# A change to a kernel

A Trainium2 kernel in raw Bass. Each change is traced through the code before it is run; then its result is given, and at the end why.

## The inputs

From the reference program:

~~~python
D_MODEL = 2048
BATCH = 1
SEQ = 128
DEPTH = 1
DEC_BATCH = 1
DEC_SEQ = 256
PAST_LEN = 128
GRID_W = 64
D_MIX = D_MODEL
GLA_WIDTH = D_MIX // 2
GLA_HEADS = 4
GLA_DV = GLA_WIDTH // GLA_HEADS
GLA_DK = GLA_DV // 2
GLA_KDIM = GLA_HEADS * GLA_DK
GLA_RANK = 16
GLA_TAU = 16.0
GLA_CHUNK = 64
HY_WIDTH = D_MIX - GLA_WIDTH
HY_ORDER = 2
HY_SHORT = 3
HY_BANDS = 16
HY_PE_DIM = 1 + 2 * HY_BANDS
HY_FILTER_HIDDEN = 64
HY_TARGET = 1e-2
HY_FAST_PCT = 0.3
HY_SLOW_PCT = 1.5
N_GROUPS = 4
EXP_PER_GROUP = 4
N_EXPERTS = N_GROUPS * EXP_PER_GROUP
TOP_K_IN_GROUP = 2
D_EXPERT = D_MODEL // 4
N_IN_COLS = 2 * GLA_KDIM + 2 * GLA_WIDTH + 2 * GLA_RANK + (HY_ORDER + 1) * HY_WIDTH
EPS = 1e-6
kernel_name = 'hybrid_gla_hyena_hmoe_diffusion_step'
~~~

The reference program's inputs, by name, type and shape:

~~~text
x_prompt: float32 [1, 128, 2048]
x_sample: float32 [1, 256, 2048]
c: float32 [1, 2048]
state_gla_fwd: float32 [1, 1, 4, 128, 256]
state_gla_bwd: float32 [1, 1, 4, 128, 256]
c_ctx: float32 [2048]
w_ada: float32 [1, 2048, 12288]
b_ada: float32 [1, 12288]
g_pre_mix: float32 [1, 2048]
g_post_mix: float32 [1, 2048]
g_pre_ffn: float32 [1, 2048]
g_post_ffn: float32 [1, 2048]
w_in: float32 [1, 2048, 6176]
w_dec_f: float32 [1, 16, 512]
b_dec_f: float32 [1, 512]
w_dec_b: float32 [1, 16, 512]
b_dec_b: float32 [1, 512]
g_gla: float32 [1, 256]
hy_conv_w: float32 [1, 3, 3072]
hy_conv_b: float32 [1, 3072]
hy_w1: float32 [1, 33, 64]
hy_b1: float32 [1, 64]
hy_w2: float32 [1, 64, 64]
hy_b2: float32 [1, 64]
hy_w3: float32 [1, 64, 4096]
hy_freq: float32 [1, 64]
hy_bias: float32 [1, 2, 1024]
g_hy: float32 [1, 1024]
w_out: float32 [1, 2048, 2048]
w_router_grp: float32 [1, 2048, 4]
b_router_grp: float32 [1, 4]
w_router_exp: float32 [1, 2048, 16]
b_router_exp: float32 [1, 16]
w_exp_gate: float32 [1, 16, 2048, 512]
w_exp_up: float32 [1, 16, 2048, 512]
w_exp_down: float32 [1, 16, 512, 2048]
~~~

## The kernel

This version passes the check below. Parts that the changes do not touch are left out, as marked.

~~~python
import math
from contextlib import ExitStack
import numpy as np
import concourse.bass as bass
from concourse import mybir
F32 = mybir.dt.float32
I32 = mybir.dt.int32
ALU = mybir.AluOpType
ACT = mybir.ActivationFunctionType
AX = mybir.AxisListType
P = 128
D = 2048
KT = D // P
SEQ, DEC = 128, 256
NT = (SEQ + DEC) // P
TOK = NT * P
COND = [0, 1, 1]
# ... lines 18 to 22 left out
HALF = HYW // 2
BANDS, HID = 16, 64
PE_DIM = 1 + 2 * BANDS
NG, EPG = 4, 4
NE = NG * EPG
DE = 512
EPS = 1e-6
NCOL = 512
COL_Q, COL_K, COL_V, COL_G = 0, 512, 1024, 2048
COL_LR, COL_HY = 3072, 3104
SLOT = 4096
RING = 3
BLK = 64
MAXB = NE + (2 * TOK - 2) // BLK
# ... lines 37 to 46 left out
def shape_constants():
    ident = np.eye(P, dtype=np.float32)
    tri = np.triu(np.ones((P, P), np.float32), 1)
    sel = np.zeros((P, 2, P), np.float32)
# ... lines 51 to 53 left out
    total = np.zeros((P, 32), np.float32)
    for j in range(4):
        total[32 * j + np.arange(NG + NE), np.arange(NG + NE)] = 1
    rows = np.concatenate([np.arange(BLK) - BLK, BLK * np.arange(MAXB + 2), BLK * np.arange(TOK // BLK) + 0.5,
                           np.full(MAXB + 1, TOK / P)])
# ... lines 59 to 65 stand in the diff
    masks[:, 0] = same & (i[:, None] <= i[None, :])
    masks[:, 1] = same & (i[:, None] >= i[None, :])
# ... lines 68 to 83 left out
    return dict(k_base=base, k_masks=masks, k_dft=dft.astype(np.float32).reshape(P, -1), k_pe=pe, k_decay=decay)
N_ROWS = BLK + MAXB + 2 + TOK // BLK + MAXB + 1
# ... lines 86 to 88 left out
    def op(self, ins, sem=None):
        sem = self.step if sem is None else sem
        ins.then_inc(sem, 1)
        self.n[sem.name] = self.n.get(sem.name, 0) + 1
        self.last = (sem, self.n[sem.name])
    def sync(self):
        self.e.wait_ge(*self.last)
ARENA = 26624
MIX = 6144
AT_ARENA = RING * SLOT
# ... lines 99 to 104 left out
def build(nc, T):
    ctx = ExitStack()
    with ctx:
        def sb(name, shape, dt=F32):
            return ctx.enter_context(nc.sbuf_tensor("s_" + name, shape, dt))
        sems = {}
        def S(name):
            if name not in sems:
                sems[name] = ctx.enter_context(nc.semaphore(name))
            return sems[name]
        mem = sb("mem", [P, MEM])
        ring_mem = mem[:, 0:AT_ARENA]
        arena = mem[:, AT_ARENA:AT_HT]
# ... lines 118 to 130 stand in the diff
        decs = sb("decs", [P, 2, HEADS, NCH])
        wpair = sb("wpair", [P, 2, NT])
# ... lines 133 to 136 left out
        ident, tri = base[:, 0:P], base[:, P:2 * P]
        sel = base[:, 2 * P:4 * P].rearrange("p (c m) -> p c m", c=2)
        total = base[:, 4 * P:4 * P + 32]
        at_row = 4 * P + 32
        pos_row = base[:, at_row:at_row + BLK]
        blk_row = base[:, at_row + BLK:at_row + BLK + MAXB + 2]
        over_row = base[:, at_row + BLK + MAXB + 2:at_row + BLK + MAXB + 2 + TOK // BLK]
# ... lines 144 to 149 stand in the diff
            assert start + n <= ARENA, (start, n)
            v = arena[0:rows, start:start + n]
            if len(shape) == 1:
                return v
            names = "abcde"[:len(shape)]
            sizes = dict(zip(names, shape))
            return v.rearrange(f"p ({' '.join(names)}) -> p {' '.join(names)}", **sizes)
        x_sb = region(2 * MIX, NT, D)
        y_sb = region(3 * MIX, NT, D)
        h_tm = region(0, NT, D)
        w1s = region(24576, HID, rows=PE_DIM)
# ... lines 161 to 167 stand in the diff
        wlr = region(21504, KT, 2 * RANK)
        wdec = region(22016, 2, NCOL)
# ... lines 170 to 192 left out
        biasr = region(25600, HALF)
        def at(start, *shape, rows=P):
# ... lines 195 to 200 stand in the diff
        rT = hdn[:, :]
        def small(*shape):
# ... lines 203 to 236 left out
        y_dram = nc.dram_tensor("y_slots", [Y_ROWS + 1, D], F32).ap()
        gate_dram = nc.dram_tensor("gate_rows", [2, D], F32).ap()
        prompt_gate = nc.dram_tensor("prompt_gate", [1, D], F32).ap()
        x_rows = [T["x_prompt"][0], T["x_sample"][0, 0:P], T["x_sample"][0, P:2 * P]]
        out_rows = [T["y_prompt"][0], T["y_sample"][0, 0:P], T["y_sample"][0, P:2 * P]]
        uses, used = {}, {b: [] for b in range(8)}
# ... lines 243 to 245 left out
        def wait_read(eng, reader, key):
            eng.wait_ge(S(f"free_{reader}{uses[key][0]}"), nth_read(reader, key))
        def take(pe, bank, key, readers=("dve",)):
            assert key not in uses, key
            if used[bank]:
                for r in uses[used[bank][-1]][1]:
                    wait_read(pe, r, used[bank][-1])
            uses[key] = (bank, readers, len(used[bank]) + 1)
            used[bank].append(key)
        def filled(key):
            return S(f"full{uses[key][0]}")
        def read(eng, key):
            bank, _, nth = uses[key]
            eng.wait_ge(S(f"full{bank}"), nth)
            return bank
        def freed(reader, key):
            return S(f"free_{reader}{uses[key][0]}")
        loads, released = [], []
        def slot_view(slot):
# ... lines 265 to 271 stand in the diff
            return slot_view(slot).rearrange("p (k n) -> p k n", k=8)
        def slot_done(ins, key=None):
            if key is None:
                n = 1 + sum(s is S("ring_used") for s, _ in released)
                ins.then_inc(S("ring_used"), 1)
                released.append((S("ring_used"), n))
            else:
                ins.then_inc(filled(key), 1)
                released.append((filled(key), uses[key][2]))
        def w_block(w, row0, col0):
            return w[row0:row0 + 8 * P, col0:col0 + NCOL].rearrange("(k p) n -> p k n", p=P)
        w_ada, w_in, w_out = T["w_ada"][0], T["w_in"][0], T["w_out"][0]
# ... lines 284 to 297 stand in the diff
        def piece_src(n):
            q, a, b = chunk_place(n // PIECES)
            rows = n % PIECES * 2 * P
            cols = q * D + 2 * a * NCOL
            return w_ada[rows:rows + 2 * P, cols:cols + 2 * NCOL].rearrange("(k p) (j c) -> p k j c", p=P, c=NCOL)[
                :, :, :, b * 256:(b + 1) * 256]
# ... lines 304 to 310 stand in the diff
            return mem[:, at_:at_ + 2 * NCOL].rearrange("p (c n) -> p c n", c=2)
        def chunk_key(m):
# ... lines 313 to 316 left out
        @block.tensor
# ... lines 318 to 332 stand in the diff
                take(pe, bank, key)
                pe.wait_ge(S("chunk_ready"), m + 1)
                for c in range(2):
                    for j in range(2):
                        r = 32 * (2 * a + j)
                        mi = mm(ps[r:r + 32, bank, b * 256:(b + 1) * 256], one_col[:, c, :],
# ... lines 339 to 384 stand in the diff
                v = next_slot(pe, w_block(w, kh * 8 * P, col0))
                for m_ in range(n):
                    bk = f"{key}_{m_}"
                    if kh == 0:
                        take(pe, banks[m_], bk, readers)
                    if m_ == 2 and between:
# ... lines 391 to 398 stand in the diff
                        else:
                            m = mm(ps[:, banks[m_], :], hT[:, kk, m_ * P:(m_ + 1) * P], v[:, k, :],
                                   start=(kk == 0), stop=(kk == KT - 1))
                        if k == 7 and (m_ < n - 1 or kh == 0):
                            if kh == 1:
                                m.then_inc(filled(bk), 1)
# ... lines 405 to 411 left out
                if (key, kh) in ADA_SUMS:
                    ada_sum(ADA_SUMS[key, kh])
# ... lines 414 to 420 stand in the diff
                j = k % 4
                m = mm(ps[32 * j:32 * j + 32, 4, 0:TOK], wlr[:, k, :], hT[:, k, :], start=(k < 4), stop=(k >= KT - 4),
                       skip_group_check=True)
            m.then_inc(filled("lr"), 1)
            wait_read(pe, "act", "lr")
            pe.wait_ge(S("in_dec"), 128)
            for d in range(2):
                for h in range(HEADS):
                    take(pe, 4 + h % 2, f"la{d}{h}", ("act", "dve"))
                    mm(ps[:, 4 + h % 2, 0:TOK], wdec[:, d, h * DK:(h + 1) * DK], lrT,
                       start=True, stop=True).then_inc(filled(f"la{d}{h}"), 1)
# ... lines 432 to 434 left out
            for d in range(2):
                pe.wait_ge(S("ks_ready"), d + 1)
                for t in range(NT):
# ... lines 438 to 440 left out
                    m.then_inc(filled(f"ks{d}{t}"), 1)
# ... lines 442 to 478 left out
            def gla_head(h):
                yield from gla_updates(h)
                gla_scores(h, 0)
                yield
                for t in range(NT):
                    if t + 1 < NT:
                        gla_scores(h, t + 1)
                    gla_output(h, t)
                    yield
# ... lines 488 to 571 left out
            def turn_y(g, banks):
                pe.wait_ge(*((S("ygla_ready"), NT * HEADS), (S("yhy_ready"), NT))[g])
                for kt in range(8):
                    bank = banks[kt % 2]
                    take(pe, bank, f"yT{g}{kt}", ("act",))
                    for t in range(NT):
                        src = gtm[:, t, kt * P:(kt + 1) * P] if g == 0 else \
                            z2[:, t, kt // 4, (kt % 4) * P:(kt % 4 + 1) * P]
                        toks = slice(t * P, (t + 1) * P) if g == 0 or t == 0 else slice(SEQ + t - 1, TOK, 2)
                        m = tr(ps[:, bank, toks], src, ident)
                    m.then_inc(filled(f"yT{g}{kt}"), 1)
# ... lines 583 to 592 left out
            mod_columns(3, 6)
            out_half(0, 1)
            out_half(1, 1)
            out_half(2, 0)
            out_half(2, 1)
            pe.wait_ge(S("mod_ready"), 3)
            mod_columns(4, 6)
            def turn_h2(t):
                pe.wait_ge(S("x2_scaled"), t + 1)
                for g in range(4):
# ... lines 603 to 606 left out
                    for i in range(4):
                        kt = 4 * g + i
                        m = tr(ps[:, bank, i * P:(i + 1) * P], h_tm[:, t, kt * P:(kt + 1) * P], ident)
                    m.then_inc(filled(key), 1)
            def route(t):
# ... lines 612 to 616 left out
                toks = slice(t * P, (t + 1) * P)
# ... lines 618 to 621 left out
                if t == NT - 1:
                    m.then_inc(filled("routerT"), 1)
# ... lines 624 to 792 left out
            stored_rows(ORDER[2], 4, range(4))
# ... lines 794 to 807 stand in the diff
                pieces[0] += 1
                if n < 4:
                    sp.wait_ge(*released[max(i for i in range(KT) if loads[i][0] == 2)])
                else:
                    sp.wait_ge(S("piece_used"), n - 3)
                v = piece_view(n).rearrange("p k (j c) -> p k j c", j=2)
                for j in range(2):
                    sp.dma_start(v[:, :, j, :], piece_src(n)[:, :, j, :]).then_inc(S(f"piece{n % 4}"), 16)
            for i, (slot, src) in enumerate(loads):
                before = [n for n in range(i) if loads[n][0] == slot]
                if before:
                    sp.wait_ge(*released[before[-1]])
                v = slot_view(slot)
                if len(src.shape) == 3:
# ... lines 822 to 829 stand in the diff
                if j < 4:
                    w = (wu, wg)[j % 2][e].rearrange("(p k) n -> p k n", k=KT)[:, 8 * (j // 2):8 * (j // 2) + 8, :]
# ... lines 832 to 834 left out
                sp.dma_start(weights(e, j), w).then_inc(S(f"w{i}"), 16)
            wait_read(sp, "dve", "c32")
            load_weights(0, 3)
            sp.wait_ge(S("piece_used"), CHUNKS * PIECES)
            load_weights(0, 2)
            for s in (1, 0):
                sp.wait_ge(*released[max(i for i in range(len(loads)) if loads[i][0] == s)])
                load_weights(0, s)
            sp.wait_ge(S("x2_ready"), NT)
            load_weights(0, 4)
            load_weights(1, 1)
            for t in range(NT):
                if t == NT - 1:
                    sp.wait_ge(filled("h223"), uses["h223"][2])
                    load_weights(1, 2)
                wait_read(sp, "act", f"h2{t}3")
                sp.dma_start(h_dram[t * P:(t + 1) * P, :], h_tm[:, t, :]).then_inc(S("h_stored"), 16)
# ... lines 852 to 864 left out
            for n, t in enumerate(ORDER[:2]):
                sp.wait_ge(S("out_ready"), n + 1)
                sp.dma_start(out_rows[t], yga[t][0]).then_inc(S("out_done"), 16)
            for half in range(2):
                c = slice(half * (D // 2), (half + 1) * (D // 2))
                sp.wait_ge(S("out_ready"), half + 3)
                sp.dma_start(out_rows[ORDER[2]][:, c], yga[ORDER[2]][0][:, c]).then_inc(S("out_done"), 16)
            sp.wait_ge(S("out_done"), 16 * (NT + 1))
        @block.gpsimd
        def _(pool):
# ... lines 875 to 887 left out
            g.op(nc.gpsimd.memset(reset[:, :].rearrange("p (c s) -> p c s", s=CHUNK)[:, :, 0:1], 0.0), S("pool_const"))
# ... lines 889 to 898 stand in the diff
                           ).then_inc(S("in_lr"), 16)
            pool.wait_ge(S("wdec_zero"), 1)
            for j in range(4):
                r = 32 * j
                pool.dma_start(wdec[r:r + RANK, 0, :], T["w_dec_f"][0]).then_inc(S("in_dec"), 16)
                pool.dma_start(wdec[r + RANK:r + 2 * RANK, 1, :], T["w_dec_b"][0]).then_inc(S("in_dec"), 16)
            pool.dma_start(masks[:, :, :], T["k_masks"]).then_inc(S("in_masks"), 16)
# ... lines 906 to 912 left out
            for h in range(HEADS):
# ... lines 914 to 917 left out
                for d, name in enumerate(("state_gla_fwd", "state_gla_bwd")):
                    pool.dma_start(Sst[:, d, 2, :], T[name][0, 0, h]).then_inc(S("in_s0"), 16)
                wait_read(pool, "dve", f"upd{h}11")
                for d, name in enumerate(("new_fwd", "new_bwd")):
                    pool.dma_start(T[name][0, 0, h], Sst[:, d, 1, :]).then_inc(S("state_out"), 16)
            for i in range(3):
                rows = slice((NE - 1) * BLK + i * DEC, (NE - 1) * BLK + (i + 1) * DEC)
                pool.dma_start(y_dram[rows, :], T["x_sample"][0]).then_inc(S("y_filled"), 16)
            pool.wait_ge(S("in_base"), 16)
# ... lines 927 to 930 left out
            pool.dma_start(decay, T["k_decay"][:, :, 0:HALF]).then_inc(S("in_decay"), 16)
            pool.dma_start(dft, T["k_dft"].rearrange("p (i m) -> p i m", m=P)).then_inc(S("in_dft"), 16)
            for hb in range(2):
                for o in range(2):
                    ho = 2 * hb + o
                    cols = slice(hb * HALF, (hb + 1) * HALF)
                    if ho > 0:
                        pool.wait_ge(S("taps_read"), ho)
                        load_w3(hb, o)
                        if ho == 2:
                            pool.dma_start(decay, T["k_decay"][:, :, cols]).then_inc(S("in_decay"), 16)
                        pool.wait_ge(S("G_done"), ho)
                    pool.dma_start(biasr, T["hy_bias"][0, o:o + 1, cols].broadcast_to([P, HALF])).then_inc(S("in_bias"), 16)
            pool.wait_ge(S("mod_ready"), 2)
            for c in range(2):
                pool.dma_start(gate_dram[c].rearrange("(j n) -> j n", j=4), mod[c:P:32, 2, :]
                               ).then_inc(S("gate_rows"), 16)
            wait_read(pool, "dve", "c32")
            for t in range(NT):
                pool.dma_start(x_sb[:, t, :], x_rows[t]).then_inc(S("in_x_again"), 16)
            pool.wait_ge(S("gate_rows"), 32)
            wait_read(pool, "act", "yT17")
            for t in range(NT):
                pool.dma_start(y_sb[:, t, :], gate_dram[COND[t]:COND[t] + 1, :].broadcast_to([P, D])
                               ).then_inc(S("in_gate"), 16)
            pool.wait_ge(S("mod_ready"), 4)
            pool.dma_start(prompt_gate.rearrange("o (j n) -> (o j) n", j=4), mod[0:P:32, 5, :]
                           ).then_inc(S("prompt_gate_row"), 16)
            g.op(nc.gpsimd.memset(wr, 0.0))
            g.sync()
            wrg, wre = T["w_router_grp"][0], T["w_router_exp"][0]
            pool.dma_start(wr[:, :, 0:NG], wrg.rearrange("(k p) n -> p k n", p=P)).then_inc(S("in_router"), 16)
            pool.dma_start(wr[:, :, NG:NG + NE], wre.rearrange("(k p) n -> p k n", p=P)).then_inc(S("in_router"), 16)
            pool.dma_start(br[:, 0:NG], T["b_router_grp"].broadcast_to([P, NG])).then_inc(S("in_router"), 16)
            pool.dma_start(br[:, NG:NG + NE], T["b_router_exp"].broadcast_to([P, NE])).then_inc(S("in_router"), 16)
# ... lines 966 to 1004 left out
        def _(act):
            a = Engine(act, S("act_step"))
# ... lines 1007 to 1012 stand in the diff
            for dst, src in ((w1s, T["hy_w1"][0]), (w2s[:, 0:HID], T["hy_w2"][0]), (w2s[:, HID:2 * HID], T["hy_w2"][0]),
                             (pe_sb, T["k_pe"]), (fcol[0:HID, 0:1], T["hy_b1"].rearrange("a h -> h a")),
# ... lines 1015 to 1028 stand in the diff
            def roots(col, n, width):
                a.sync()
                s = stat[:, col:col + n]
                a.op(A(s, s, ACT.Sqrt, bias=stat[:, 62:63], scale=1.0 / width), S("rms"))
            act.wait_ge(S("in_x"), 16 * NT)
            for t in range(NT):
# ... lines 1035 to 1047 stand in the diff
                a.op(A(dst, ps[:, b, 0:n], func), freed("act", key))
            for m_ in range(4):
# ... lines 1050 to 1083 left out
            def conv_middle(hb, part, m_):
                key, c = f"hy{hb}{part}_{m_}", part * 8 + hb * 4 + m_
                b = read(act, key)
                a.op(A(hyT[:, m_, :], ps[:, b, 0:TOK], ACT.Identity, bias=colB[:, 72 + c:73 + c],
                       scale=colB[:, 24 + c:25 + c]), freed("act", key))
# ... lines 1089 to 1228 left out
            with act.Fori(0, stored) as b:
# ... lines 1230 to 1234 left out
                rows = y_dram[bass.ds(b * BLK, BLK), :].rearrange("r (a c n) -> r a c n", a=2, c=2)
# ... lines 1236 to 1263 left out
        def _(dve):
# ... lines 1265 to 1267 left out
            def inverse_roots(col, n):
                rms_n[0] += 1
                dve.wait_ge(S("rms"), rms_n[0])
                v.op(ve.reciprocal(stat[:, col:col + n], stat[:, col:col + n]))
# ... lines 1272 to 1278 stand in the diff
                b = read(dve, key)
                u, n = ftmp[0:n_rows, 0, :], ftmp[0:n_rows, 1, :]
                v.op(ve.tensor_scalar(u, ps[0:n_rows, b, 0:TOK], fcol[0:n_rows, bcol:bcol + 1], fcol[0:n_rows, 2:3],
                                      ALU.add, ALU.mult),
                     freed("dve", key))
                v.sync()
                v.op(ve.tensor_scalar(n, u, 1 / (2 * math.pi), MAGIC, ALU.mult, ALU.add))
                v.sync()
                v.op(ve.tensor_scalar(n, n, MAGIC, None, ALU.subtract))
                v.sync()
                v.op(ve.scalar_tensor_tensor(out=u, in0=n, scalar=-TWO_PI_HI, in1=u, op0=ALU.mult, op1=ALU.add))
                v.sync()
# ... lines 1291 to 1316 stand in the diff
                    v.op(ve.tensor_tensor(mod[:, q, :], mod[:, q, :], g, ALU.mult), S("mod_ready"))
            def ada_steps():
                for m in range(CHUNKS):
                    before = [i for i in range(m) if SUMS_AT[i] == SUMS_AT[m]]
                    if before:
                        bank, _, nth = uses[chunk_key(before[-1])]
                        dve.wait_ge(S(f"full{bank}"), nth)
                    for i in range(PIECES):
                        n = PIECES * m + i
                        dve.wait_ge(S(f"piece{n % 4}"), 32 * (n // 4 + 1))
                        for k in range(2):
                            for c in range(2):
                                w, scale, o = piece_view(n)[:, k, :], sT[:, 2 * i + k, c:c + 1], chunk_sums(m)[:, c, :]
# ... lines 1330 to 1341 left out
            ada = ada_steps()
# ... lines 1343 to 1369 stand in the diff
                    wait_read(dve, "act", f"la{d}{h}")
# ... lines 1371 to 1406 left out
            run(20)
# ... lines 1408 to 1414 stand in the diff
                        dve.wait_ge(S("state_out"), 32 * h)
                    if i == 2:
                        dve.wait_ge(S("in_s0"), 32 * (h + 1))
                    for d in range(2):
                        c, old, new = SCAN[d][i]
                        key = f"upd{h}{i}{d}"
                        upd, sem = ps[:, read(dve, key), 0:DV], freed("dve", key)
# ... lines 1422 to 1439 left out
            def meanwhile(h, event):
                if h == 2:
                    run(1)
# ... lines 1443 to 1449 stand in the diff
                meanwhile(h, 4)
                for t in range(NT):
                    if t + 1 < NT:
                        mask_scores(h, t + 1)
                    gate_output(h, t)
                    meanwhile(h, 5 + t)
# ... lines 1456 to 1550 left out
            dve.wait_ge(S("in_masks"), 16)
# ... lines 1552 to 1559 stand in the diff
            gla_head(3)
# ... lines 1561 to 1594 left out
            def h_columns2(t, groups=(1, 3)):
                for g in groups:
                    b = read(dve, f"h2T{t}{g}")
                    for i in range(4):
                        kt = 4 * g + i
# ... lines 1600 to 1816 left out
    T = {name: nc.dram_tensor("in_" + name, a.shape, mybir.dt.from_np(a.dtype), kind="ExternalInput").ap()
         for name, a in arrays.items()}
    for name, shape in _OUTS:
        T[name] = nc.dram_tensor("out_" + name, shape, F32, kind="ExternalOutput").ap()
# ... lines 1821 to 1823 left out
~~~

## The check

Each version is built for the chip and then run in the instruction-level simulator with its race detector on. The run must end, and the outputs must be finite and agree with the reference within bounds. A version can fail by a data race, a semaphore race, a deadlock, NaN or inf, wrong values, a read of memory that it has not written, or a refusal by the build. The simulator fills memory that was never written with NaN and refuses most reads of bytes that still belong to an earlier tile.

## Change 1, to the kernel above

~~~diff
--- before.py
+++ after.py
@@ -59,7 +59,11 @@
     rows[BLK + MAXB + 2] = -0.5
     tokens = np.arange(P)[:, None] + P * np.arange(NT)[None, :] - TOK
     lower = (np.arange(P) >= BLK)[:, None]
-    base = np.concatenate([ident, tri, sel.reshape(P, 2 * P), total, np.tile(rows, (P, 1)), tokens, lower], 1).astype(np.float32)
+    conds = np.zeros((P, 32), np.float32)
+    for j in range(4):
+        for c in range(2):
+            conds[32 * j + c, c] = 1
+    base = np.concatenate([ident, tri, sel.reshape(P, 2 * P), total, np.tile(rows, (P, 1)), tokens, lower, conds], 1).astype(np.float32)
     masks = np.zeros((P, 2, P), np.int32)
     i = np.arange(P)
     same = (i[:, None] // CHUNK) == (i[None, :] // CHUNK)
@@ -118,13 +122,13 @@
         hT = mem[:, AT_HT:AT_MOD].rearrange("p (k t) -> p k t", k=KT)
         mod = mem[:, AT_MOD:AT_GAIN].rearrange("p (q n) -> p q n", q=6)
         gain = mem[:, AT_GAIN:MEM].rearrange("p (q n) -> p q n", q=4)
-        base = sb("base", [P, 4 * P + 32 + N_ROWS + NT + 1])
+        base = sb("base", [P, 4 * P + 32 + N_ROWS + NT + 1 + 32])
         masks = sb("masks", [P, 2, P], I32)
         ones = sb("ones", [P, P])
         attm = sb("attm", [P, 2, 2, P])
         sT = sb("sT", [P, KT, 32])
         modT = sb("modT", [P, 2, 2, KT])
-        colA = sb("colA", [P, 50])
+        colA = sb("colA", [P, 98])
         colB = sb("colB", [P, 96])
         hdn = sb("hdn", [P, TOK])
         stat = sb("stat", [P, 64])
@@ -144,6 +148,7 @@
         none_row = base[:, at_row + N_ROWS - MAXB - 1:at_row + N_ROWS]
         tok_less = base[:, at_row + N_ROWS:at_row + N_ROWS + NT]
         second_half = base[:, at_row + N_ROWS + NT:at_row + N_ROWS + NT + 1]
+        conds = base[:, at_row + N_ROWS + NT + 1:at_row + N_ROWS + NT + 33]
         ps = ctx.enter_context(nc.psum_tensor("ps", [P, 8, NCOL], F32))
         def region(start, *shape, rows=P):
             n = int(np.prod(shape))
@@ -161,7 +166,7 @@
         w2s = region(24640, 2 * HID, rows=HID)
         pe_sb = region(24768, TOK, rows=PE_DIM)
         ftmp = region(23552, 2, TOK)
-        rowsA = region(25856, P, rows=50)
+        rowsA = region(25856, P, rows=98)
         rowsB = region(25984, P, rows=96)
         reset = region(26112, TOK)
         one_col = region(26496, 2, 32)
@@ -195,6 +200,8 @@
             v = mem[0:rows, start:start + int(np.prod(shape))]
             names = "abc"[:len(shape)]
             return v.rearrange(f"p ({' '.join(names)}) -> p {' '.join(names)}", **dict(zip(names, shape)))
+        wq = [at(AT_ARENA + MIX, 8, NCOL), at(AT_ARENA + 2 * MIX + 1024, 8, NCOL)]
+        ada_rows = at(AT_ARENA + 3 * MIX + 1024, 2, NCOL)
         wr = at(AT_GAIN, KT, 32)
         br = mem[:, AT_GAIN + 512:AT_GAIN + 512 + NG + NE]
         rt_at = [AT_GAIN + 544]
@@ -265,7 +272,7 @@
             return ring_mem[:, SLOT * slot:SLOT * (slot + 1)]
         def next_slot(pe, src):
             i = len(loads)
-            slot = i % RING if i < KT else (i - KT + 1) % 2
+            slot = i % RING if i < 8 else i % 2
             nth = 1 + sum(n == slot for n, _ in loads)
             loads.append((slot, src))
             pe.wait_ge(S(f"ring{slot}"), 16 * nth)
@@ -284,14 +291,15 @@
         SCAN = [[(0, None, 0), (1, 0, 1), (2, 2, 3), (3, 3, 4), (4, 4, 5)],
                 [(1, None, 0), (0, 0, 1), (5, 2, 3), (4, 3, 4), (3, 4, 5)]]
         STATE_IN = [{1: 0, 2: 2, 3: 3, 4: 4, 5: 5}, {0: 0, 5: 2, 4: 3, 3: 4, 2: 5}]
-        ADA_BANK = 6
-        ADA_KEYS = ["ada0", "ada1", "ada2", "ada3", "ada4", "ada5"]
+        SHIFT, SCALE = 0, 1
+        Q_LOAD_AFTER = {3: 0, 9: 1}
         CHUNKS, PIECES = 16, 8
-        ADA_SUMS = {("q", 1): 0, ("k", 1): 1, ("v0", 1): 2, ("v1", 0): 3, ("v1", 1): 4, ("g0", 0): 5, ("g0", 1): 6,
-                    ("g1", 0): 7, ("g1", 1): 8, ("hy00", 1): 9, ("hy01", 1): 10, ("hy10", 0): 12,
+        ADA_SUMS = {("k", 0): 0, ("k", 1): 1, ("v0", 1): 2, ("v1", 0): 3, ("v1", 1): 4, ("g0", 0): 5, ("g0", 1): 6,
+                    ("g1", 0): 7, ("hy00", 0): 8, ("hy00", 1): 9, ("hy01", 1): 10, ("hy10", 0): 12,
                     ("wo1", 0): 13, ("wo2", 0): 14, ("wo2", 1): 15}
-        PIECES_AFTER = {1: 8, 2: 8, 3: 3, 4: 6, 5: 4, 6: 7, 7: 7, 8: 8, 9: 9, 10: 7, 11: 5, 12: 4, 13: 6, 14: 4,
-                        15: 6, 16: 4, 17: 8, 18: 2, 20: 2, 22: 2, 24: 2, 25: 4, 27: 4, 28: 6, 29: 2}
+        PIECES_AFTER = {7: 2, 9: 1, 10: 1, 11: 1, 12: 1, 13: 1, 14: 1, 16: 4, 17: 3, 18: 6, 19: 4, 20: 7, 21: 7, 22: 8,
+                        23: 9, 24: 8, 25: 6, 26: 5, 27: 6, 28: 4, 29: 7, 30: 4, 31: 8, 32: 2, 34: 2, 36: 2, 38: 2,
+                        39: 4, 41: 4, 42: 6, 43: 2}
         assert sum(PIECES_AFTER.values()) == CHUNKS * PIECES
         def chunk_place(m):
             return 2 + m // 4, m // 2 % 2, m % 2
@@ -304,7 +312,7 @@
         def piece_view(n):
             at_ = 2 * SLOT + n % 4 * (SLOT // 4)
             return mem[:, at_:at_ + SLOT // 4].rearrange("p (k n) -> p k n", k=2)
-        SUMS_AT = [{1: AT_ARENA + 2 * MIX, 3: AT_ARENA, 5: AT_ARENA + 1536, 7: AT_ARENA, 8: AT_ARENA + 1536,
+        SUMS_AT = [{0: AT_ARENA + 3 * MIX, 1: AT_ARENA + 2 * MIX, 3: AT_ARENA, 5: AT_ARENA + 1536, 7: AT_ARENA, 8: AT_ARENA + 1536,
                     10: AT_ARENA + 1536, 14: AT_ARENA + MIX}.get(m, AT_MOD) for m in range(CHUNKS)]
         def chunk_sums(m):
             at_ = SUMS_AT[m]
@@ -318,15 +326,9 @@
         def _(pe):
             mm, tr = nc.tensor.matmul, nc.tensor.transpose
             pe.wait_ge(S("in_base"), 16)
-            pe.wait_ge(S("in_rowsA"), 16 * 6)
+            pe.wait_ge(S("in_rowsA"), 16 * 9)
             take(pe, 5, "colA")
-            tr(ps[:, 5, 0:50], rowsA, ident[0:50, 0:50]).then_inc(filled("colA"), 1)
-            pe.wait_ge(S("in_rowsB"), 32)
-            take(pe, 4, "colB")
-            tr(ps[:, 4, 0:96], rowsB, ident[0:96, 0:96]).then_inc(filled("colB"), 1)
-            pe.wait_ge(S("in_mlp"), 16 * 9)
-            take(pe, 3, "hid1")
-            mm(ps[0:HID, 3, 0:TOK], w1s, pe_sb, start=True, stop=True).then_inc(filled("hid1"), 1)
+            tr(ps[:, 5, 0:98], rowsA, ident[0:98, 0:98]).then_inc(filled("colA"), 1)
             def ada_sum(m):
                 q, a, b = chunk_place(m)
                 key, bank = chunk_key(m), 7
@@ -339,46 +341,85 @@
                                 chunk_sums(m)[:, c, j * 256:(j + 1) * 256], start=(c == 0), stop=(c == 1),
                                 skip_group_check=True)
                 mi.then_inc(filled(key), 1)
-            ada_at = [0]
-            def ada_step():
-                third, k = divmod(ada_at[0], KT)
-                ada_at[0] += 1
-                w = next_slot(pe, w_ada[k * P:(k + 1) * P, third * SLOT:(third + 1) * SLOT])
-                for n in range(8):
-                    bank, j = ADA_BANK + n // 4, n % 4
-                    key = ADA_KEYS[third * 2 + n // 4]
-                    if k == 0 and j == 0:
-                        take(pe, bank, key)
-                    m = mm(ps[32 * j:32 * j + 32, bank, :], sT[:, k, :], w[:, n, :], start=(k == 0),
-                           stop=(k == KT - 1), skip_group_check=True)
-                    if k == KT - 1 and n == 3:
-                        m.then_inc(filled(key), 1)
-                slot_done(m, key if k == KT - 1 else None)
+            def ada_step(g, i):
+                kh, q = i // 2, (SCALE, SHIFT)[i % 2]
+                w = next_slot(pe, w_block(w_ada, kh * 8 * P, q * D + g * NCOL))
+                bank, key = (6 if g % 2 == 0 else 4) + q, f"ada{g}{q}"
+                if kh == 0:
+                    take(pe, bank, key, ("act",))
+                for kk in range(8):
+                    k, j = 8 * kh + kk, kk % 4
+                    m = mm(ps[32 * j:32 * j + 32, bank, :], sT[:, k, :], w[:, kk, :], start=(k < 4), stop=(k >= KT - 4),
+                           skip_group_check=True)
+                slot_done(m, key if kh == 1 else None)
+            def ada_columns(g):
+                bank, key = 6 if g % 2 == 0 else 4, f"cols{g}"
+                for q in range(2):
+                    wait_read(pe, "act", f"ada{g}{q}")
+                take(pe, bank, key)
+                for q in range(2):
+                    for i in range(4):
+                        at_ = 32 * (4 * q + i)
+                        m = mm(ps[:, bank, at_:at_ + 32], ada_rows[:, q, i * P:(i + 1) * P], conds, start=True, stop=True,
+                               skip_group_check=True)
+                m.then_inc(filled(key), 1)
             def x_turn(kt):
                 take(pe, kt % 2, f"xT{kt}", ("act",))
                 for t in range(NT):
                     m = tr(ps[:, kt % 2, t * P:(t + 1) * P], h_tm[:, t, kt * P:(kt + 1) * P], ident)
                 m.then_inc(filled(f"xT{kt}"), 1)
-            pe.wait_ge(S("sT_ready"), 2)
-            for k in range(KT):
-                ada_step()
-                if k == KT - 8:
-                    pe.wait_ge(S("hid_ready"), 1)
-                    take(pe, 3, "hid2")
-                    mm(ps[:, 3, 0:TOK], w2s, ftmp[0:HID, 1, :], start=True, stop=True).then_inc(filled("hid2"), 1)
-                    pe.wait_ge(S("x_scaled"), NT)
-                if KT - 8 <= k < KT - 1:
-                    for kt in range(3 * (k - KT + 8), min(KT, 3 * (k - KT + 8) + 3)):
-                        x_turn(kt)
             def mod_columns(q, bank):
                 take(pe, bank, f"modT{q}")
                 for m_ in range(4):
                     m = tr(ps[:, bank, m_ * P:(m_ + 1) * P], mod[:, q, m_ * P:(m_ + 1) * P], ident)
                 m.then_inc(filled(f"modT{q}"), 1)
-            wait_read(pe, "dve", ADA_KEYS[0])
-            mod_columns(0, 2)
-            pe.wait_ge(S("mod_ready"), 1)
-            mod_columns(1, 3)
+            def q_products(g, m_):
+                for kt in range(4 * g, 4 * g + 4):
+                    if m_ == 0:
+                        pe.wait_ge(S("h_modulated"), kt + 1)
+                    m = mm(ps[:, m_, 0:TOK], wq[kt // 8][:, kt % 8, m_ * P:(m_ + 1) * P], hT[:, kt, :],
+                           start=(kt == 0), stop=(kt == KT - 1))
+                if g == 3:
+                    m.then_inc(filled(f"q_{m_}"), 1)
+            pe.wait_ge(S("sT_ready"), 2)
+            ada_step(0, 0)
+            pe.wait_ge(S("in_rowsB"), 32)
+            take(pe, 4, "colB")
+            tr(ps[:, 4, 0:96], rowsB, ident[0:96, 0:96]).then_inc(filled("colB"), 1)
+            ada_step(0, 1)
+            ada_step(0, 2)
+            ada_step(0, 3)
+            pe.wait_ge(S("in_mlp"), 16 * 9)
+            take(pe, 3, "hid1")
+            mm(ps[0:HID, 3, 0:TOK], w1s, pe_sb, start=True, stop=True).then_inc(filled("hid1"), 1)
+            pe.wait_ge(S("x_scaled"), NT)
+            for kt in range(KT):
+                x_turn(kt)
+                if kt == 3:
+                    ada_columns(0)
+                    ada_step(1, 0)
+                if kt == 9:
+                    ada_step(1, 1)
+            pe.wait_ge(S("hid_ready"), 1)
+            take(pe, 3, "hid2")
+            mm(ps[:, 3, 0:TOK], w2s, ftmp[0:HID, 1, :], start=True, stop=True).then_inc(filled("hid2"), 1)
+            pe.wait_ge(S("in_q0"), 16)
+            for g in range(4):
+                if g == 2:
+                    pe.wait_ge(S("in_q1"), 16)
+                for m_ in range(4):
+                    if g == 0:
+                        take(pe, m_, f"q_{m_}", ("act",))
+                    q_products(g, m_)
+                    if g == 3:
+                        continue
+                    if m_ == 2:
+                        ada_columns(g + 1)
+                    elif m_ < 2:
+                        ada_step(g + 1, 2 + m_)
+                    elif g < 2:
+                        ada_step(g + 2, 0)
+                        ada_step(g + 2, 1)
             def project_half(key, kind, w, col0, kh, readers=("act",), between=None, banks=(0, 1, 2, 3),
                              head=iter(()), turn=iter(())):
                 n = 4 if kind == "fm" else NT
@@ -391,8 +432,6 @@
                         between()
                     for k in range(8):
                         kk = kh * 8 + k
-                        if key == "q" and m_ == 0:
-                            pe.wait_ge(S("h_modulated"), kk + 1)
                         if kind == "fm":
                             m = mm(ps[:, banks[m_], 0:TOK], v[:, k, m_ * P:(m_ + 1) * P], hT[:, kk, :],
                                    start=(kk == 0), stop=(kk == KT - 1))
@@ -414,7 +453,6 @@
             def project(key, kind, w, col0, readers=("act",), banks=(0, 1, 2, 3)):
                 for kh in range(2):
                     project_half(key, kind, w, col0, kh, readers, None, banks)
-            project("q", "fm", w_in, COL_Q)
             pe.wait_ge(S("in_lr"), 16)
             take(pe, 4, "lr", ("act",))
             for k in range(KT):
@@ -794,14 +832,10 @@
             kept_rows(ORDER[2], 4)
         @block.sync
         def _(sp):
-            def small_loads():
-                sp.dma_start(rowsA[0:16, :], T["c_ctx"].rearrange("(k p) -> k p", p=P)).then_inc(S("in_rowsA"), 16)
-                sp.dma_start(rowsA[16:32, :], T["c"][0].rearrange("(k p) -> k p", p=P)).then_inc(S("in_rowsA"), 16)
-                sp.dma_start(rowsA[32:40, :], T["g_hy"][0].rearrange("(k p) -> k p", p=P)).then_inc(S("in_rowsA"), 16)
-                sp.dma_start(rowsA[40:42, :], T["g_gla"][0].rearrange("(k p) -> k p", p=P)).then_inc(S("in_rowsA"), 16)
-                sp.dma_start(rowsA[42:46, :], T["b_dec_f"][0].rearrange("(k p) -> k p", p=P)).then_inc(S("in_rowsA"), 16)
-                sp.dma_start(rowsA[46:50, :], T["b_dec_b"][0].rearrange("(k p) -> k p", p=P)).then_inc(S("in_rowsA"), 16)
-                sp.dma_start(base[:, :], T["k_base"]).then_inc(S("in_base"), 16)
+            def load_q(kh):
+                if kh == 1:
+                    sp.wait_ge(S("x_scaled"), NT)
+                sp.dma_start(wq[kh], w_block(w_in, kh * 8 * P, COL_Q)).then_inc(S(f"in_q{kh}"), 16)
             pieces = [0]
             def load_piece():
                 n = pieces[0]
@@ -822,8 +856,10 @@
                     v = v.rearrange("p (k n) -> p k n", k=8)
                 sp.dma_start(v, src).then_inc(S(f"ring{slot}"), 16)
                 if i == 0:
-                    small_loads()
-                for _ in range(PIECES_AFTER.get(i - KT, 0)):
+                    sp.dma_start(base[:, :], T["k_base"]).then_inc(S("in_base"), 16)
+                if i in Q_LOAD_AFTER:
+                    load_q(Q_LOAD_AFTER[i])
+                for _ in range(PIECES_AFTER.get(i, 0)):
                     load_piece()
             wu, wg, wd = T["w_exp_up"][0], T["w_exp_gate"][0], T["w_exp_down"][0]
             def load_weights(e, j):
@@ -889,10 +925,10 @@
             pool.wait_ge(S("rows_zero"), 2)
             bias = T["b_ada"][0].rearrange("(q j n) -> j q n", j=4, n=NCOL)
             for c in range(2):
-                pool.dma_start(mod[c:P:32, :, :], bias).then_inc(S("in_rows"), 16)
-            for i, name in enumerate(("g_pre_mix", "g_post_mix", "g_pre_ffn", "g_post_ffn")):
+                pool.dma_start(mod[c:P:32, 2:, :], bias[:, 2:, :]).then_inc(S("in_rows"), 16)
+            for i, name in enumerate(("g_post_mix", "g_pre_ffn", "g_post_ffn")):
                 for c in range(2):
-                    pool.dma_start(gain[c:P:32, i, :], T[name].rearrange("a (j n) -> (a j) n", j=4)
+                    pool.dma_start(gain[c:P:32, i + 1, :], T[name].rearrange("a (j n) -> (a j) n", j=4)
                                    ).then_inc(S("in_rows"), 16)
             pool.wait_ge(S("h_modulated"), 1)
             pool.dma_start(wlr, w_in[:, COL_LR:COL_LR + 2 * RANK].rearrange("(k p) n -> p k n", p=P)
@@ -1007,6 +1043,14 @@
             A = nc.scalar.activation
             def load(dst, src, sem):
                 act.dma_start(dst, src).then_inc(S(sem), 16)
+            b_ada = T["b_ada"][0]
+            for rows, src in ((slice(0, 16), T["c_ctx"]), (slice(16, 32), T["c"][0]), (slice(32, 40), T["g_hy"][0]),
+                              (slice(40, 42), T["g_gla"][0]), (slice(42, 46), T["b_dec_f"][0]),
+                              (slice(46, 50), T["b_dec_b"][0]), (slice(50, 66), b_ada[0:D]),
+                              (slice(66, 82), b_ada[D:2 * D]), (slice(82, 98), T["g_pre_mix"][0])):
+                load(rowsA[rows, :], src.rearrange("(k p) -> k p", p=P), "in_rowsA")
+            for t in range(NT):
+                load(x_sb[:, t, :], x_rows[t], "in_x")
             load(rowsB[0:72, :], T["hy_conv_w"][0].rearrange("j (m p) -> (j m) p", p=P), "in_rowsB")
             load(rowsB[72:96, :], T["hy_conv_b"][0].rearrange("(m p) -> m p", p=P), "in_rowsB")
             b2, freq = T["hy_b2"].rearrange("a h -> h a"), T["hy_freq"].rearrange("a h -> h a")
@@ -1015,14 +1059,10 @@
                              (fcol[0:HID, 1:2], b2), (fcol[HID:P, 1:2], b2), (fcol[0:HID, 2:3], freq),
                              (fcol[HID:P, 2:3], freq)):
                 load(dst, src, "in_mlp")
-            for t in range(NT):
-                load(x_sb[:, t, :], x_rows[t], "in_x")
             wait_read(act, "dve", "colA")
             act.wait_ge(S("sT_zero"), 1)
             for c in range(2):
                 a.op(A(sT[:, :, c], colA[:, 16 * c:16 * c + 16], ACT.Silu), S("sT_ready"))
-            act.wait_ge(S("sin_arg"), 1)
-            a.op(A(ftmp[0:HID, 1, :], ftmp[0:HID, 0, :], ACT.Sin), S("hid_ready"))
             def squares(src, junk, col):
                 a.sync()
                 a.op(A(junk, src, ACT.Square, accum_out=stat[:, col:col + 1]))
@@ -1035,13 +1075,24 @@
                 squares(x_sb[:, t, :], h_tm[:, t, :], t)
             act.wait_ge(S("eps_ready"), 1)
             roots(0, NT, D)
+            def x_column(kt):
+                b = read(act, f"xT{kt}")
+                a.op(A(hT[:, kt, :], ps[:, b, 0:TOK], ACT.Copy), freed("act", f"xT{kt}"))
+            def ada_copy(g):
+                if g > 0:
+                    act.wait_ge(filled(f"cols{g - 1}"), uses[f"cols{g - 1}"][2])
+                for q in (SCALE, SHIFT):
+                    b = read(act, f"ada{g}{q}")
+                    a.op(A(ada_rows[:, q, :], ps[:, b, :], ACT.Copy), freed("act", f"ada{g}{q}"))
+            ada_copy(0)
+            act.wait_ge(S("sin_arg"), 1)
+            a.op(A(ftmp[0:HID, 1, :], ftmp[0:HID, 0, :], ACT.Sin), S("hid_ready"))
+            for kt in range(KT):
+                x_column(kt)
             act.wait_ge(S("sin_arg"), 2)
             a.op(A(hdn[:, :], ftmp[:, 0, :], ACT.Sin), S("hdn_ready"))
-            def h_columns(name):
-                for kt in range(KT):
-                    b = read(act, f"{name}{kt}")
-                    a.op(A(hT[:, kt, :], ps[:, b, 0:TOK], ACT.Copy), freed("act", f"{name}{kt}"))
-            h_columns("xT")
+            for g in range(1, 4):
+                ada_copy(g)
             def copy_out(key, dst, func=ACT.Copy):
                 b = read(act, key)
                 n = dst.shape[-1]
@@ -1272,7 +1323,7 @@
                 v.sync()
             v.op(ve.memset(stat[:, 62:63], EPS), S("eps_ready"))
             b = read(dve, "colA")
-            v.op(ve.tensor_copy(colA[:, :], ps[:, b, 0:50]), freed("dve", "colA"))
+            v.op(ve.tensor_copy(colA[:, :], ps[:, b, 0:98]), freed("dve", "colA"))
             b = read(dve, "colB")
             v.op(ve.tensor_copy(colB[:, :], ps[:, b, 0:96]), freed("dve", "colB"))
             def sine_argument(key, bcol, n_rows):
@@ -1291,26 +1342,19 @@
                 v.op(ve.scalar_tensor_tensor(out=u, in0=n, scalar=-TWO_PI_LO, in1=u, op0=ALU.mult, op1=ALU.add))
                 v.sync()
                 v.op(ve.tensor_scalar(u, u, PI_SAFE, -PI_SAFE, ALU.min, ALU.max), S("sin_arg"))
-            dve.wait_ge(S("in_mlp"), 16 * 9)
-            sine_argument("hid1", 0, HID)
             def mod_chunk(m):
                 if m == 0:
-                    dve.wait_ge(S("in_rows"), 16 * 10)
+                    dve.wait_ge(S("in_rows"), 16 * 8)
                 b = read(dve, chunk_key(m))
                 q, a, h = chunk_place(m)
                 r, cols = slice(64 * a, 64 * a + 64), slice(256 * h, 256 * h + 256)
                 v.op(ve.tensor_tensor(mod[r, q, cols], mod[r, q, cols], ps[r, b, cols], ALU.add),
                      freed("dve", chunk_key(m)))
             def mod_row(q):
-                dve.wait_ge(S("in_rows"), 16 * 10)
-                if q < 2:
-                    b = read(dve, ADA_KEYS[q])
-                    v.op(ve.tensor_tensor(mod[:, q, :], mod[:, q, :], ps[:, b, :], ALU.add), freed("dve", ADA_KEYS[q]))
-                if q % 3 == 0:
-                    return
-                v.sync()
-                g = gain[:, {1: 0, 2: 1, 4: 2, 5: 3}[q], :]
-                if q % 3 == 1:
+                dve.wait_ge(S("in_rows"), 16 * 8)
+                v.sync()
+                g = gain[:, {2: 1, 4: 2, 5: 3}[q], :]
+                if q == 4:
                     v.op(ve.scalar_tensor_tensor(out=mod[:, q, :], in0=mod[:, q, :], scalar=1.0, in1=g, op0=ALU.add,
                                                  op1=ALU.mult), S("mod_ready"))
                 else:
@@ -1343,27 +1387,43 @@
             def run(n):
                 for _ in range(n):
                     next(ada)
-            inverse_roots(0, NT)
-            for t in range(NT):
-                v.op(ve.tensor_scalar(h_tm[:, t, :], x_sb[:, t, :], stat[:, t:t + 1], None, ALU.mult), S("x_scaled"))
-            sine_argument("hid2", 1, P)
-            mod_row(0)
-            mod_row(1)
             def mod_columns(q, i):
                 b = read(dve, f"modT{q}")
                 v.op(ve.tensor_copy(modT[:, i, :, :].rearrange("p c (j m) -> p c j m", j=4),
                                     ps[:, b, :].rearrange("p (m j r) -> p r j m", m=4, j=4)[:, 0:2, :, :]),
                      freed("dve", f"modT{q}"))
-            mod_columns(0, 0)
-            mod_columns(1, 1)
-            v.sync()
-            wait_read(dve, "act", f"xT{KT - 1}")
-            for kt in range(KT):
-                for c, toks in ((0, slice(0, SEQ)), (1, slice(SEQ, TOK))):
-                    v.op(ve.tensor_scalar(hT[:, kt, toks], hT[:, kt, toks], modT[:, 1, c, kt:kt + 1],
-                                          modT[:, 0, c, kt:kt + 1], ALU.mult, ALU.add),
-                         S("h_modulated") if c == 1 else None)
-            run(26)
+            def modulate(g):
+                kts = slice(4 * g, 4 * g + 4)
+                key = f"cols{g}"
+                b = read(dve, key)
+                sums = ps[:, b, 0:256].rearrange("p (q i n) -> p q n i", q=2, n=32)[:, :, 0:2, :]
+                col = lambda at_: colA[:, at_ + 4 * g:at_ + 4 * g + 4].unsqueeze(1).to_broadcast([P, 2, 4])
+                shift, scale = modT[:, 0, :, kts], modT[:, 1, :, kts]
+                v.op(ve.tensor_tensor(scale, sums[:, SCALE], col(66), ALU.add))
+                v.op(ve.tensor_tensor(shift, sums[:, SHIFT], col(50), ALU.add), freed("dve", key))
+                v.sync()
+                v.op(ve.scalar_tensor_tensor(out=scale, in0=scale, scalar=1.0, in1=col(82), op0=ALU.add, op1=ALU.mult))
+                v.sync()
+                for kt in range(4 * g, 4 * g + 4):
+                    wait_read(dve, "act", f"xT{kt}")
+                    for c, toks in ((0, slice(0, SEQ)), (1, slice(SEQ, TOK))):
+                        v.op(ve.tensor_scalar(hT[:, kt, toks], hT[:, kt, toks], modT[:, 1, c, kt:kt + 1],
+                                              modT[:, 0, c, kt:kt + 1], ALU.mult, ALU.add),
+                             S("h_modulated") if c == 1 else None)
+            inverse_roots(0, NT)
+            for t in range(NT):
+                v.op(ve.tensor_scalar(h_tm[:, t, :], x_sb[:, t, :], stat[:, t:t + 1], None, ALU.mult), S("x_scaled"))
+            dve.wait_ge(S("in_mlp"), 16 * 9)
+            sine_argument("hid1", 0, HID)
+            modulate(0)
+            sine_argument("hid2", 1, P)
+            modulate(1)
+            run(4)
+            modulate(2)
+            run(8)
+            modulate(3)
+            run(4)
+            run(2)
             for d in range(2):
                 for h in range(HEADS):
                     b = read(dve, f"la{d}{h}")
@@ -1408,7 +1468,7 @@
             mod_chunk(5)
             run(16)
             mod_chunk(6)
-            run(4)
+            run(6)
             def state_updates(h):
                 for i in range(5):
                     if i == 1 and h > 0:
@@ -1443,7 +1503,7 @@
                     if event % 2 == 1:
                         short_conv(0, 0, event // 2)
                 else:
-                    run((2, 1, 2, 1, 1, 1, 2, 2)[event])
+                    run((2, 2, 2, 2, 1, 1, 2, 2)[event])
             def gla_head(h):
                 state_updates(h)
                 mask_scores(h, 0)
@@ -1552,8 +1612,8 @@
             wait_read(dve, "act", "g0_2")
             mod_chunk(7)
             gla_head(0)
+            gla_head(1)
             mod_chunk(8)
-            gla_head(1)
             wait_read(dve, "act", "g1_2")
             gla_head(2)
             mod_chunk(9)
~~~

### Trace

1. Hunks in order.
 - `base` gains 32 `conds` columns; `colA` and `rowsA` grow to 98.
 - `wq[0]`, `wq[1]` and `ada_rows` are views of `mem`.
 - `next_slot` has a new slot rule; `ADA_SUMS`, `PIECES_AFTER` and `SUMS_AT[0]` change.
 - PE: `ada_step(g, i)` on banks 6/7 and 4/5, new `ada_columns`, and q products in banks 0-3. `project("q")` is removed.
 - SP: small loads are removed, `load_q` added.
 - Pool: `in_rows` falls from 10 DMAs to 8.
 - ACT: `rowsA` and x loads, `ada_copy`, Sin moved.
 - DVE: `modulate(g)` replaces rows 0 and 1; `run` counts change; `mod_chunk(8)` moves.

2. Space. `mem` is 12288+26624+6144+3072+2048 = 50176 floats, 200704 B. MAXB is 27 and N_ROWS 127, so `base` is 707 floats, 2828 B. Adding masks 1024, ones 512, attm 2048, sT 2048, modT 256, colA 392, colB 384, hdn 1536, stat 256, decs 192 and wpair 24 gives 212204 B. The Trainium skill's SBUF page puts the usable size near 208 KiB. The growth is 320 B and about 600 B remain. Any tensors at lines 133 to 136 are left out, so a small risk stays open.

3. Small rows. `rowsA` gets 9 ACT DMAs, and PE waits `16 * 9`. Rows 0-15, 16-31, 32-39, 40-41, 42-45, 46-49, 50-65, 66-81 and 82-97 cover all 98. The transpose uses `ident[0:98, 0:98]` and DVE copies 98 columns. `in_rows` is 2 + 3·2 = 8 DMAs, matching `16 * 8`. `bias[:, 2:, :]` and `mod[c:P:32, 2:, :]` are both 4×4×512. The only uses of mod rows 0/1 and gain row 0 visible before were `mod_row(0)` and `mod_row(1)`, now removed.

4. Arena addresses, relative to AT_ARENA. `wq[0]` is 6144..10240, `wq[1]` 13312..17408, `ada_rows` 19456..20480, chunk 0 sums 18432..19456, chunk 1 sums 12288..13312. `x_sb` is 12288..18432. Does loading `wq[1]` overwrite live x? `load_q(1)` waits `x_scaled >= NT`, the last DVE read; the ACT squares precede it through `rms`. Chunk 1 is written by DVE after its own x reads. Does anything else use 6144..10240 or 13312..17408 meanwhile, such as the q destinations or `Sst`? Those regions are in left-out lines.

5. Load order. PE calls give: (0,0..3) loads 0-3, (1,0) 4, (1,1) 5, (1,2) 6, (1,3) 7, (2,0),(2,1) 8,9, (2,2),(2,3) 10,11, (3,0),(3,1) 12,13, (3,2),(3,3) 14,15. That is 16 = KT. Slots are 0,1,2,0,1,2,0,1, then 0,1 alternating. Slot 2 is last used by load 5, and pieces n<4 wait for `released[5]`. `load_q(1)` follows load 9, which needs load 7 released at g=0, m_=1; PE needs `in_q1` only at g=2. No cycle.

6. Values. `ada_step` writes quadrant j=k%4, with start at k<4 and stop at k>=12, so each quadrant has one group. The PSUM page says a start clears bits only in the written quadrants, so the four open groups do not clear each other. `ada_columns` computes `ada_rows.T @ conds`; conds[32j+c, c]=1 sums the four quadrants. Output columns are 32·(4q+i)+c, matching the rearrange with i=4, n=32. Each is a single matmul, so clearing bits harms nothing. Shift bias is column 50, scale bias 66, gain 82; scale becomes (1+s+b)·gain. The [P,2,4] shapes agree. One PSUM input per DVE instruction is legal.

7. Bank order. Bank 6: ada00, cols0, ada20, cols2. Bank 7: ada01, ada21, then chunks. Bank 4: colB, ada10, cols1, ada30, cols3, lr. Bank 5: colA, ada11, ada31. Each `take` waits on the previous key's readers. `ada_columns` also waits for both ACT copies. `ada_copy(g)` waits `filled(cols{g-1})` before rewriting `ada_rows`. In `modulate` the freeing increment is on the second PSUM read; VectorE is strict FIFO in the Trainium skill. The `v.sync()` after each stage waits on the last op.

8. Start-up cycle? ACT runs ada_copy(0), waits `sin_arg` 1, then x columns. PE issues hid1 before x turns; DVE does hid1 after scaling and before `modulate(0)`. x_turn(2) needs x_column(0), which needs only `sin_arg` 1. cols0 is at kt=3 and `modulate(0)` needs xT0..3. hid2 follows x_turn(15); ACT waits `sin_arg` 2 after all columns. ada_copy(1) needs load 7 at g=0, reached after `modulate(0)`. Closed.

9. Pieces. How much is one `run` step? The yield is left out. One piece per step would make the old `run(26)` need piece 25, loaded after i=21, which waits for load 19, used by k after the la matmuls if k is projected there. Those wait for DVE, which would still be running. Two steps per piece fits the passing code and `run(16)` for a whole chunk of 8. On that reading the new runs 4+8+4+2 cover 9 pieces.

10. By hand: pieces 0,1 follow load 7; 2 follows 9; 3 follows 10; 4..7 follow 11..14; 8..11 follow 16. `run(4)` uses 0,1 after `modulate(1)`. `modulate(2)` needs loads to 11, before which only pieces 0..3 are issued. `run(8)` uses 2..5; piece 5 waits `piece_used` 2 and follows load 12, whose slot was released by load 10. `modulate(3)` needs load 15; piece 7 before it waits `piece_used` 4, met inside `run(8)`. Piece 8 waits `piece_used` 5 and follows load 16, freed by load 14. No cycle.

11. Later drift. Old prefix through k kh 0 was 16 pieces, new 12: a lag of 4, repaid at loads 24, 25, 26 and 29. DVE lag is 8 steps, also 4 pieces, repaid by `run(6)` and +2 steps in heads 0, 1 and 3. The two schedules move together. For load 18, piece 14 waits use 11 with DVE at 9; previously piece 18 waited use 15 with DVE at 13. Same margin.

12. `ada_sum(8)` moves from g1 kh 1 to hy00 kh 0, and `mod_chunk(8)` moves after `gla_head(1)`. Piece 71 follows load 26, the load hy00 kh 0 uses, so PE can wait for it. Bank 7 requires chunk 7 freed, done before `gla_head(0)`. Whether PE's head-1 work must follow that sum is in left-out generator interleaving; nothing printed shows a cycle. Chunk 0 sums now live apart from chunk 2's, so their missing mutual wait is harmless.

13. Later slots swap parity, yet the final waits use `max(... loads[i][0] == s)`, so they follow the slots actually assigned.

14. Weighing. No printed line gives a certain fault. The riskiest new access is the `wq[1]` load over `x_sb`, closed by `sp.wait_ge(S("x_scaled"), NT)`. Residual risk: hidden arena neighbours (race), hidden DVE interleaving (deadlock), tight SBUF. The forecast is a pass.

Verdict before the run: it passes the check (chance of passing: 73 in 100).

### Result

The version deadlocked.

~~~text
DeadlockException: Deadlock detected!
simulate(): machine quiescent with 6 timeline(s) still parked — deadlock:
  Core 0: DVE waits for PE, PE waits for DVE.
  The program has branches, so an instruction said to be still to come may never run.
  Core 0: DVE is stuck at I-7891 (TensorCopy, kernel.py:1392): full6 (Sem111) is 41 and must be >= 42. PE I-2122 (Matmult, kernel.py:374) would add 1, but comes 4 instructions after I-2118, where PE is stuck; 4 more instructions would add to it.
  Core 0: PE is stuck at I-2118 (EventSemaphore, just before kernel.py:374): mod_ready (Sem151) is 2 and must be >= 3. DVE I-7894 (TensorTensor, kernel.py:1361) would add 1, but comes 2 instructions after I-7891, where DVE is stuck.
  Core 0: PL is stuck at I-5191 (DMACopy, kernel.py:993): mod_ready (Sem151) is 2 and must be >= 4. DVE I-7894 (TensorTensor, kernel.py:1361) would add 1, but comes 2 instructions after I-7891, where DVE is stuck.
  Core 0: SP is stuck at I-4626 (DMACopy, kernel.py:871): full5 (Sem102) is 54 and must be >= 55. PE I-2203 (Matmult, kernel.py:670) would add 1, but comes 75 instructions after I-2118, where PE is stuck; 1 more instruction would add to it.
  Core 0: ACT is stuck at I-5749 (EventSemaphore, just before kernel.py:1237): full3 (Sem113) is 19 and must be >= 20. PE I-2142 (Matmult, kernel.py:670) would add 1, but comes 21 instructions after I-2118, where PE is stuck; 2 more instructions would add to it.
~~~

## Trying a fix

The message shows DVE in `mod_columns(4, ...)`, waiting for the transposes that raise `full6` to 42. PE stands before those transposes at `pe.wait_ge(S("mod_ready"), 3)`, with the count at 2. In the old kernel, rows 1, 2, 4 and 5 each raised `mod_ready` once, so row 4 gave 3. The change removed `mod_row(1)`, and `modulate` raises `h_modulated` but not `mod_ready`; now row 4 gives 2 and row 5, behind the stuck copy, gives 3. Pool's wait for 4 could never be met, and its wait for 2 is now met only by row 4. A repair must restore one count before row 2. Lowering the three printed waits would also do, but any left-out wait would stay wrong. One increment on the last scale of `modulate(3)` restores every count.

~~~diff
--- before.py
+++ after.py
@@ -1403,5 +1403,6 @@
                 v.op(ve.tensor_tensor(shift, sums[:, SHIFT], col(50), ALU.add), freed("dve", key))
                 v.sync()
-                v.op(ve.scalar_tensor_tensor(out=scale, in0=scale, scalar=1.0, in1=col(82), op0=ALU.add, op1=ALU.mult))
+                v.op(ve.scalar_tensor_tensor(out=scale, in0=scale, scalar=1.0, in1=col(82), op0=ALU.add, op1=ALU.mult),
+                     S("mod_ready") if g == 3 else None)
                 v.sync()
                 for kt in range(4 * g, 4 * g + 4):
~~~

`modulate(3)` brings `mod_ready` to 1, and rows 2, 4 and 5 bring it to 2, 3 and 4, which the three printed waits ask for. The following `v.sync()` waits on the semaphore of the last op, so it still covers the scale. No space, bank or load changes. The remaining risk is a fault behind the deadlock: a race in the left-out regions or a wrong value in the rewritten modulation. Since the run got as far as row 4, a pass is likely. Chance of passing: 86 in 100.

The patched version passed the check.

The pass confirms that the missing `mod_ready` count caused the deadlock and that the check finds no second fault behind it. It does not measure a chip, on which the patched version was not run. The patch cures the fault and gives up no part of the change. One sentence is too strong: "A repair must restore one count before row 2". Lowering the waits for 3, 2 and 4 by one is another cure, as the next sentence allows.

## Why change 1 failed

The deciding rule comes from the code and the message: a `wait_ge` on a semaphore that each increment raises by 1 needs that many increments before it. What protected these lines before the change was the call `mod_row(1)`, whose last op was the first increment of `mod_ready`. A chip would hang too, as the Trainium skill's hang page names an unsatisfiable set of semaphore waits as a cause.

The trace in hindsight. Step 3 went wrong. It said "The only uses of mod rows 0/1 and gain row 0 visible before were `mod_row(0)` and `mod_row(1)`, now removed". It assumed that the removed calls left nothing but data behind, though `mod_row` ends in `S("mod_ready")`. The quoted sentence is also false as a list of uses: PE's `mod_columns(0, 2)` and `mod_columns(1, 3)` read mod rows 0 and 1, and the diff deletes those calls too. Step 1 also omits the deleted `pe.wait_ge(S("mod_ready"), 1)`.

The printed code was enough, except that the calls of `mod_row` for rows 2, 4 and 5 are in left-out lines and have to be taken as one call to a row, with no other increment of `mod_ready` there; the counts in the message agree with that. `mod_row` now looks up `{2: 1, 4: 2, 5: 3}[q]`, so it can run only for three rows, while Pool's printed `pool.wait_ge(S("mod_ready"), 4)` asks for four. PE's wait for 3 stands directly before `mod_columns(4, 6)`, which needs only row 4, in the failing version the second increment.

On that reading step 14's "No printed line gives a certain fault" is false. Its residual deadlock risk was placed in hidden DVE interleaving, another place. The piece and slot arithmetic of steps 5 and 10 recounts correctly.

To carry over. When a change removes a call that increments a shared counting semaphore, list all remaining increments in order and recompute every later threshold on every engine, including waits the diff does not touch.
